# A change to a kernel

A Trainium2 kernel in Tile. Each change is traced through the code before it is run; then its result is given, and at the end why.

## The inputs

From the reference program:

~~~python
D_MODEL = 2048
BATCH = 1
SEQ = 256
DEPTH = 1
MIX_WIDTH = D_MODEL
MLA_V = 128
MLA_HEADS = (MIX_WIDTH // 2) // MLA_V
MLA_NOPE = 128
MLA_ROPE = 64
MLA_QK = MLA_NOPE + MLA_ROPE
Q_LORA = D_MODEL // 4
KV_LORA = D_MODEL // 4
DIFF_V = 128
DIFF_HEADS = (MIX_WIDTH - MLA_HEADS * MLA_V) // DIFF_V
DIFF_QK = 64
DIFF_ROT = DIFF_QK // 4
ROPE_THETA = 500000.0
D_FF = -(-8 * D_MODEL // (3 * 256)) * 256
Q_BLOCK = 128
EPS = 1e-6
IN_SPLITS = (Q_LORA, KV_LORA, MLA_ROPE,
             DIFF_HEADS * 2 * DIFF_QK, DIFF_HEADS * 2 * DIFF_QK, DIFF_HEADS * DIFF_V)
IN_COLS = sum(IN_SPLITS)
kernel_name = "hybrid_mla_diffattn_parallel_heads"
_drawn_inputs = setup_inputs
def setup_inputs(seed: int = 0) -> dict:
    key = jax.random.key(seed)
    ks = jax.random.split(key, 24)
    f = jnp.float32
    def nrm(k, shape, fan_in):
        return jax.random.normal(k, shape, f) * (fan_in ** -0.5)
    def gain(k, n):
        return 1.0 + 0.02 * jax.random.normal(k, (DEPTH, n), f)
    return {
        "x": jax.random.normal(ks[0], (BATCH, SEQ, D_MODEL), f),
        "attn_norm": gain(ks[1], D_MODEL),
        "w_in": nrm(ks[2], (DEPTH, D_MODEL, IN_COLS), D_MODEL),
        "q_latent_norm": gain(ks[3], Q_LORA),
        "w_q_up": nrm(ks[4], (DEPTH, Q_LORA, MLA_HEADS * MLA_QK), Q_LORA),
        "kv_latent_norm": gain(ks[5], KV_LORA),
        "w_kv_up": nrm(ks[6], (DEPTH, KV_LORA, MLA_HEADS * (MLA_NOPE + MLA_V)), KV_LORA),
        "mla_q_norm": gain(ks[7], MLA_QK),
        "mla_k_norm": gain(ks[8], MLA_QK),
        "mla_out_norm": gain(ks[9], MLA_V),
        "diff_q_norm": gain(ks[10], DIFF_QK),
        "diff_k_norm": gain(ks[11], DIFF_QK),
        "lambda_q1": 0.1 * jax.random.normal(ks[12], (DEPTH, DIFF_QK), f),
        "lambda_k1": 0.1 * jax.random.normal(ks[13], (DEPTH, DIFF_QK), f),
        "lambda_q2": 0.1 * jax.random.normal(ks[14], (DEPTH, DIFF_QK), f),
        "lambda_k2": 0.1 * jax.random.normal(ks[15], (DEPTH, DIFF_QK), f),
        "diff_out_norm": gain(ks[16], DIFF_V),
        "w_o": nrm(ks[17], (DEPTH, MIX_WIDTH, D_MODEL), MIX_WIDTH),
        "ffn_norm": gain(ks[18], D_MODEL),
        "w_gate": nrm(ks[19], (DEPTH, D_MODEL, D_FF), D_MODEL),
        "w_up": nrm(ks[20], (DEPTH, D_MODEL, D_FF), D_MODEL),
        "w_down": nrm(ks[21], (DEPTH, D_FF, D_MODEL), D_FF),
    }
def setup_inputs(seed=0):
    import zlib
    import numpy as np
    out = dict(_drawn_inputs(seed))
    spreads = {}
    factors = {'q_latent_norm': 5.683,
     'kv_latent_norm': 3.675,
     'mla_q_norm': 5.163,
     'mla_k_norm': 5.074,
     'mla_out_norm': 4.485,
     'diff_q_norm': 5.651,
     'diff_k_norm': 6.211,
     'lambda_q2': 8.0,
     'diff_out_norm': 6.033,
     'ffn_norm': 4.86}
    for name, (base, spread) in spreads.items():
        noise = np.random.default_rng([zlib.crc32(name.encode()), seed]).standard_normal(out[name].shape)
        drawn = base * np.exp(spread * noise) if base else spread * noise
        out[name] = __import__('jax').numpy.asarray(drawn.astype(out[name].dtype))
    for name, factor in factors.items():
        out[name] = (out[name] * factor).astype(out[name].dtype)
    return out
~~~

## The kernel

This version passes the check below. Parts that the changes do not touch are left out, as marked.

~~~python
import math
from contextlib import ExitStack
import numpy as np
import concourse.bass as bass
import concourse.tile as tile
from concourse import mybir
F32 = mybir.dt.float32
F32R = mybir.dt.float32r
BF16 = mybir.dt.bfloat16
AF = mybir.ActivationFunctionType
ALU = mybir.AluOpType
AX = mybir.AxisListType
P = 128
S = 256
NT = S // P
D = 2048
DFF = 5632
H = 8
NOPE, ROPE, QK = 128, 64, 192
LORA = 512
DQK, DROT = 64, 16
THETA = 500000.0
EPS = 1e-6
LAMBDA_INIT = 0.8 - 0.6 * math.exp(-0.3 * 0)
NEG = -1e38
FFN_COLS = [1024, 1024, 1024, 1024, 1024, 512]
FFN_PARTS = [[0, 1], [2, 3], [4, 5]]
GROUPS = {"ckv": (D, 576), "cq": (D, 512), "dq": (D, 1024), "dk": (D, 1024), "dv": (D, 1024)}
# ... lines 29 to 33 left out
for _p, _gs in enumerate(FFN_PARTS):
    for _n in range(2):
        GROUPS[f"down{_p}{_n}"] = (sum(FFN_COLS[g] for g in _gs), 1024)
def blocks_of(cols):
    n = -(-cols // 512)
    return [(i * (cols // n), cols // n) for i in range(n)]
GC = {}
# ... lines 41 to 48 left out
NG = _at
CC = {}
# ... lines 51 to 54 left out
NCST = _at
def body(ctx, tc, a):
    nc = tc.nc
    act, dve, pool, pe = nc.scalar, nc.vector, nc.gpsimd, nc.tensor
    const = ctx.enter_context(tc.tile_pool(name="const", bufs=1))
    wsp = ctx.enter_context(tc.tile_pool(name="wsp", bufs=4))
    outer = ctx.enter_context(tc.tile_pool(name="outer", bufs=1))
    wraw = ctx.enter_context(tc.tile_pool(name="wraw", bufs=3))
    small = ctx.enter_context(tc.tile_pool(name="small", bufs=4))
    psA = ExitStack()
    ps = psA.enter_context(tc.tile_pool(name="ps", bufs=1, space=bass.MemoryType.PSUM))
    G = const.tile([P, NG], F32, name="G")
    cst = const.tile([P, NCST], F32, name="cst")
    def g(name, i=None):
        lo, hi = GC[name]
        return G[:, lo:hi] if i is None else G[:, lo + i : lo + i + 1]
    def c(name):
        lo, hi = CC[name]
        return cst[:, lo:hi]
    ident = c("id")
    rot = [0]
    banks = {"at": 1, "acc": 0, "free": 0}
    def bank(kind):
        own = banks["at"] if kind == "acc" else 1 - banks["at"]
        i = 4 * own + banks[kind] % 4
        banks[kind] += 1
        return banks["ps"].tile([P, 512], F32, name="acc" if kind == "acc" else "tr", tag=f"p{i}")
    def change_over():
        banks["at"] ^= 1
        banks["acc"] = banks["free"] = 0
    def acc_tile(wide):
        if "ps" in banks:
            return bank("acc")
        tag, n = "acc", 4
        if wide:
            if rot[0] % 6 >= 4:
                tag, n = "sc", 2
            rot[0] += 1
        return ps.tile([P, 512], F32, name="acc", tag=tag, bufs=n)
    def tr_tile():
        if "ps" in banks:
            return bank("free")
        return ps.tile([P, 512], F32, name="tr", tag="tr", bufs=2)
    def sc_tile():
        return ps.tile([P, 512], F32, name="sc", tag="sc", bufs=2)
    def stream(name, lhs, evac, bg=(), wide=False, pre=None, by=None, defer=False, last=False):
        k, cols = GROUPS[name]
        blocks = blocks_of(cols)
        src = a["w_" + name].rearrange("(t p) f -> t p f", p=P)
        nkc = k // P
        acc = [[acc_tile(wide) for _ in blocks] for _ in range(NT)]
        bg = list(bg)
        slots = NT * (by or nkc)
        done = [0]
        def chunk(parts, tts, blks):
            for tt in tts:
                for kc, hi, lo in parts:
                    xh, xl = lhs(kc, tt)
                    for b0, bn in blks:
                        o = acc[tt][b0 // bn][:, :bn]
                        pe.matmul(o, lhsT=xh, rhs=hi[:, b0 : b0 + bn], start=kc == 0, stop=False)
                        pe.matmul(o, lhsT=xh, rhs=lo[:, b0 : b0 + bn], start=False, stop=False)
                    for b0, bn in blks:
                        o = acc[tt][b0 // bn][:, :bn]
                        pe.matmul(o, lhsT=xl, rhs=hi[:, b0 : b0 + bn], start=False, stop=kc == nkc - 1)
                    upto = len(bg) * min(NT * kc + tt + 1, slots) // slots
                    while done[0] < upto:
                        bg[done[0]]()
                        done[0] += 1
        for t in range(nkc // 2):
            raw = wraw.tile([P, 2, 1024], F32, name="raw")
            wt = src[t].rearrange("p (j f) -> p j f", j=2)
            if pre:
                pre(t, lambda j: nc.sync.dma_start(out=raw[:, j : j + 1, :cols], in_=wt[:, j : j + 1]))
            if not pre or t:
                nc.sync.dma_start(out=raw[:, :, :cols], in_=wt)
            parts = []
            for j in range(2):
                hi = wsp.tile([P, 1024], F32R, name="whi")
                lo = wsp.tile([P, 1024], F32R, name="wlo")
                act.copy(out=hi[:, :cols], in_=raw[:, j, :cols])
                dve.tensor_tensor(
                    out=lo[:, :cols], in0=raw[:, j, :cols], in1=hi[:, :cols].bitcast(F32), op=ALU.subtract
                )
                parts.append((2 * t + j, hi, lo))
                if not (last and t == nkc // 2 - 1):
                    chunk(parts, range(NT), blocks)
                    parts = []
            for tt in range(NT if parts else 0):
                for b in range(len(blocks)):
                    chunk(parts, [tt], [blocks[b]])
                    evac(tt, b, *blocks[b], acc[tt][b][:, : blocks[b][1]])
        if last:
            return None
        if "ps" in banks:
            change_over()
        def finish():
            for tt in range(NT):
                for b, (b0, bn) in enumerate(blocks):
                    evac(tt, b, b0, bn, acc[tt][b][:, :bn])
        if defer:
            return finish
        finish()
    def stream7(name, lhs, order, sums, evac, bg=(), by=2, early=None):
        src = a["w_" + name].rearrange("(t p) f -> t p f", p=P)
        F = ffn["F"]
        bg = list(bg)
        done = [0, 0]
        final = [t for t in order if t in sums][-1]
        lasts = {i: order[-1] if i in (2, 3, 4, 8) else final for i in range(1, 9)}
        assert order[0] not in sums and order[-1] not in sums
        p = {}
        def background():
            done[1] += 1
            while done[0] < min(len(bg), len(bg) * done[1] // (4 * by)):
                bg[done[0]]()
                done[0] += 1
        def product(i, t, parts):
            first = i not in p
            if first:
                p[i] = bank("acc" if i in (2, 3, 4, 8) else "free")
            n = 3 * len(parts)
            k = 0
            for xh, xl, wh, wl in parts:
                for x, w in ((xh, wh), (xh, wl), (xl, wh)):
                    k += 1
                    pe.matmul(p[i], lhsT=x, rhs=w, start=first and k == 1, stop=t == lasts[i] and k == n)
        def cut(hi, lo, in_):
            act.copy(out=hi, in_=in_)
            dve.tensor_tensor(out=lo, in0=in_, in1=hi.bitcast(F32), op=ALU.subtract)
        def pieces():
            return [wsp.tile([P, 1024], F32R, name=n) for n in ("whi", "wlo")]
        def seven(t, raw):
            th = [F.tile([P, 1024], F32R, name=f"th{i}") for i in range(2)]
            tl = [F.tile([P, 1024], F32R, name=f"tl{i}") for i in range(2)]
            b1, b2 = pieces(), pieces()
            T = F.tile([P, 1024], F32, name="T")
# ... lines 192 to 203 left out
            S = [(sums[t][0][:, i], sums[t][1][:, i]) for i in range(4)]
            k1, k2 = 2 * t, 2 * t + 1
            def of(ops, half):
                return tuple(x[:, 512 * half : 512 * half + 512] for x in ops)
            for i, x, w in (
                (1, lhs(k1, 0), of(b1, 0)),
                (2, lhs(k2, 0), of(b2, 0)),
                (3, S[3], of(b2, 1)),
                (5, S[0], of((th[0], tl[0]), 0)),
                (7, S[2], of((th[0], tl[0]), 1)),
                (6, S[1], of((th[1], tl[1]), 0)),
                (4, lhs(k2, 1), of((th[1], tl[1]), 1)),
            ):
                product(i, t, [(*x, *w)])
                if i in (2, 5, 7, 4):
                    background()
        def eight(t, raw):
            w = []
            for j in range(2):
                w.append(pieces())
                cut(*w[j], raw[:, j])
            def part(i, j):
                tt, half = {2: (0, 0), 3: (0, 1), 4: (1, 0), 8: (1, 1)}[i]
                return (*lhs(2 * t + j, tt), *(v[:, 512 * half : 512 * half + 512] for v in w[j]))
            if t != order[-1]:
                for j in range(2):
                    for i in (2, 3, 4, 8):
                        product(i, t, [part(i, j)])
                        if i in (3, 8):
                            background()
            else:
                for i in (2, 3, 4, 8):
                    product(i, t, [part(i, j) for j in range(2)])
                    background()
        u = {}
        for t in order:
            raw = wraw.tile([P, 2, 1024], F32, name="raw")
            nc.sync.dma_start(out=raw, in_=src[t].rearrange("p (j f) -> p j f", j=2))
            if t in sums:
                seven(t, raw)
            else:
                eight(t, raw)
            if t == final:
                u = {i: F.tile([P, 512], F32, name="ev", bufs=6) for i in (2, 3, 4, 8)}
                act.copy(out=u[2], in_=p[1])
                for o, b, x in ((3, 6, 2), (4, 7, 3), (8, 5, 4), (3, 5, 3)):
                    dve.tensor_tensor(out=u[o], in0=p[b], in1=u[x], op=ALU.add)
                for i, tt, b in ((2, 0, 0), (4, 1, 0), (8, 1, 1), (3, 0, 1)) if early else ():
                    early(tt, b, u[i])
        assert done[0] == len(bg)
        change_over()
        for i, tt, b in ((2, 0, 0), (3, 0, 1), (4, 1, 0), (8, 1, 1)):
            evac(tt, b, p[i], u[i])
    def sums7(name, hi, lo):
        F = ffn["F"]
        parts = [F.tile([P, 4, P], F32R, name=name + x) for x in "hl"]
        def f():
            h = F.tile([P, 2, S], F32, name="h", tag="ev", bufs=6)
            c = F.tile([P, 4, P], F32, name="hc", tag="ev", bufs=6)
            dve.tensor_tensor(out=h, in0=hi.bitcast(F32), in1=lo.bitcast(F32), op=ALU.add)
            a11, a12, a21, a22 = h[:, 0, :P], h[:, 1, :P], h[:, 0, P:], h[:, 1, P:]
            for o, in0, in1, op in (
                (0, a21, a22, ALU.add), (2, a11, a21, ALU.subtract),
                (1, c[:, 0], a11, ALU.subtract), (3, a12, c[:, 1], ALU.subtract),
            ):
                dve.tensor_tensor(out=c[:, o], in0=in0, in1=in1, op=op)
            act.copy(out=parts[0], in_=c)
            dve.tensor_tensor(out=parts[1], in0=c, in1=parts[0].bitcast(F32), op=ALU.subtract)
        return parts, f
    def rstd_of(ss, n, r):
        shape = list(r.shape)
        dve.tensor_scalar(out=ss, in0=ss, scalar1=1.0 / n, scalar2=EPS, op0=ALU.mult, op1=ALU.add)
        e = neghalf
        for d in shape[1:-1]:
            e = e.unsqueeze(1)
        pool.tensor_tensor(out=r, in0=ss, in1=e.to_broadcast(shape), op=ALU.pow)
        return r
    def rstd_tile(name, shape):
        return small.tile(shape, F32, name=name, tag=name, bufs=1)
    def nop():
        pass
    def both(f, h):
        def run():
            f()
            h()
        return run
    flip = [0]
    def copy(out, in_, scale=None):
        flip[0] ^= 1
        if flip[0]:
            act.activation(out=out, in_=in_, func=AF.Copy, scale=1.0 if scale is None else scale)
        elif scale is None:
            dve.tensor_copy(out=out, in_=in_)
        else:
            dve.tensor_scalar(out=out, in0=in_, scalar1=scale, scalar2=None, op0=ALU.mult)
    def split(hi, lo, in_, gain):
        act.activation(out=hi, in_=in_, func=AF.Copy, scale=gain)
        dve.scalar_tensor_tensor(
            out=lo, in0=in_, scalar=gain, in1=hi.bitcast(F32), op0=ALU.mult, op1=ALU.subtract
        )
    neghalf = const.tile([P, 1], F32, name="neghalf")
    pool.memset(neghalf, -0.5)
    warm = const.tile([P, 1], F32, name="warm")
    act.activation(out=warm, in_=neghalf, func=AF.Exp)
    zeros = wsp.tile([P, 512], BF16, name="zeros", tag="wlo")
    dve.memset(zeros, 0.0)
    idle = tr_tile()
    for _ in range(10):
        pe.matmul(idle, lhsT=zeros[:, :P], rhs=zeros, start=True, stop=True)
    A = ExitStack()
    att = A.enter_context(tc.tile_pool(name="att", bufs=1))
    def nat8(name):
        return att.tile([P, NT, 1024], F32, name=name, tag="nat8", bufs=3)
    def nat4(name):
        return att.tile([P, NT, 512], F32, name=name, tag="nat4", bufs=2)
    def squares():
        return att.tile([P, 512], F32, name="sq", tag="sq", bufs=2)
    xth = [outer.tile([P, 8, S], F32R, name=f"xth{i}", tag=f"xth{i}") for i in range(2)]
    xtl = [outer.tile([P, 8, S], F32R, name=f"xtl{i}", tag=f"xtl{i}") for i in range(2)]
    xt = [att.tile([P, n], F32, name=f"xt{i}", tag="nat8", bufs=3) for i, n in enumerate((16 + 6 * S, 8 * S, 2 * S))]
    def x_at(kc):
        i, k0 = (0, 0) if kc < 6 else (1, 6) if kc < 14 else (2, 14)
        at = (16 if i == 0 else 0) + (kc - k0) * S
        return xt[i], at
    def x_load(kc, n):
        tile_, at = x_at(kc)
        lead = 16 if kc == 0 else 0
        nc.sync.dma_start(
            out=tile_[:, at - lead : at + n * S], in_=a["xT"][:, 16 + kc * S - lead : 16 + (kc + n) * S]
        )
    def x_piece(t, first_raw):
# ... lines 335 to 340 left out
        for kc in (2 * t, 2 * t + 1):
            if t == 0:
                x_load(kc, 1)
                first_raw(kc)
            tile_, at = x_at(kc)
            split(xth[kc // 8][:, kc % 8], xtl[kc // 8][:, kc % 8], tile_[:, at : at + S], xt[0][:, kc : kc + 1])
    def x_lhs(kc, tt):
        sl = slice(tt * P, (tt + 1) * P)
        return xth[kc // 8][:, kc % 8, sl], xtl[kc // 8][:, kc % 8, sl]
    x_v = a["x"].rearrange("(t p) d -> p t d", p=P)
    rx = small.tile([P, NT], F32, name="rx", bufs=1)
    ssx4 = small.tile([P, NT, 2], F32, name="ssx4", bufs=1)
    xn = {}
    def xn_load(q):
        def f():
            xn[q] = nat8("xn")
            nc.scalar.dma_start(out=xn[q], in_=x_v[:, :, q * 1024 : (q + 1) * 1024])
        return f
    def x_stat(q):
        def f():
            for tt in range(NT):
                junk = att.tile([P, 1024], BF16, name="junk", tag="sq", bufs=2)
                act.activation(out=junk, in_=xn[q][:, tt], func=AF.Square, accum_out=ssx4[:, tt, q : q + 1])
        return f
    rx2 = small.tile([P, NT], F32, name="rx2", bufs=1)
    def x_rstd():
        ssx = small.tile([P, NT], F32, name="ssx", bufs=1)
        dve.tensor_reduce(out=ssx, in_=ssx4, axis=AX.X, op=ALU.add)
        rstd_of(ssx, D, rx)
    def norms():
        dve.tensor_tensor(out=rx2, in0=rx, in1=rx, op=ALU.mult)
        lkv[3]()
        lq[3]()
    def scales():
        lkv[4]()
        lq[4]()
    mask = const.tile([P, 2 * P], BF16, name="mask")
    gqk = const.tile([P, 1], F32, name="gqk")
    gd = const.tile([P, 1], F32, name="gd")
    dout = const.tile([P, 1], F32, name="dout")
    neglam = const.tile([P, 1], F32, name="neglam")
    tabs = {}
    def make_constants():
        pool.memset(mask[:, :P], 0.0)
        dve.tensor_copy(out=mask[:, P:], in_=c("mask"))
        dve.tensor_tensor(out=gqk, in0=g("mq"), in1=g("mk"), op=ALU.mult)
# ... lines 387 to 391 left out
        lp = small.tile([P, 2, 64], F32, name="lp", bufs=1)
        dve.tensor_tensor(out=lp[:, 0], in0=g("lq1"), in1=g("lk1"), op=ALU.mult)
        dve.tensor_tensor(out=lp[:, 1], in0=g("lq2"), in1=g("lk2"), op=ALU.mult)
        ls = small.tile([P, 2], F32, name="ls", bufs=1)
        dve.tensor_reduce(out=ls, in_=lp, axis=AX.X, op=ALU.add)
        le = small.tile([P, 2], F32, name="le", bufs=1)
# ... lines 398 to 400 left out
    def make_tables(*names):
        def f():
            for name in names:
                make_table(name)
        def make_table(name):
# ... lines 406 to 408 left out
            C = const.tile([P, NT, r], F32, name="C" + name)
            T = const.tile([P, NT, r], F32, name="T" + name)
# ... lines 411 to 421 left out
    def rope(x, name, tt, n, r):
        C, T = tabs[name]
        h = r // 2
        t1, t2 = (squares()[:, : n * r].rearrange("p (n r) -> p n r", r=r) for _ in range(2))
        dve.tensor_tensor(out=t1, in0=x, in1=C[:, tt].unsqueeze(1).to_broadcast([P, n, r]), op=ALU.mult)
        dve.tensor_tensor(
            out=t2[:, :, :h], in0=x[:, :, h:], in1=T[:, tt, :h].unsqueeze(1).to_broadcast([P, n, h]), op=ALU.mult
        )
        dve.tensor_tensor(
            out=t2[:, :, h:], in0=x[:, :, :h], in1=T[:, tt, h:].unsqueeze(1).to_broadcast([P, n, h]), op=ALU.mult
        )
        dve.tensor_tensor(out=x, in0=t1, in1=t2, op=ALU.add)
# ... lines 434 to 448 left out
    def evac_scaled(dst, r=None):
        def f(tt, b, b0, bn, acc):
            copy(dst[:, tt, b0 : b0 + bn], acc, None if r is None else r[:, tt : tt + 1])
        return f
    lat = {}
    def latent(name, x, gain):
        ss = small.tile([P, NT], F32, name="ss" + name, bufs=1)
        T = outer.tile([P, 2, 4, S], F32R, name="T" + name, tag="T" + name)
# ... lines 457 to 459 left out
        def stat():
            for tt in range(NT):
                sq = squares()
                act.activation(out=sq[:, :LORA], in_=x[:, tt, :LORA], func=AF.Square, accum_out=ss[:, tt : tt + 1])
        def norm():
            dve.tensor_tensor(out=ss, in0=ss, in1=rx2, op=ALU.mult)
            rstd_of(ss, LORA, r)
        def scale():
            dve.tensor_tensor(out=r, in0=r, in1=rx, op=ALU.mult)
            dve.tensor_tensor(out=r2, in0=r, in1=r, op=ALU.mult)
        def tr(i):
            def f():
                t = tr_tile().rearrange("p (j s) -> p j s", j=2)
                for j in range(2):
                    for tt in range(NT):
                        cc = 2 * i + j
                        pe.transpose(
                            out=t[:, j, tt * P : (tt + 1) * P], in_=x[:, tt, cc * P : (cc + 1) * P], identity=ident
                        )
                for j in range(2):
                    cc = 2 * i + j
                    split(T[:, 0, cc], T[:, 1, cc], t[:, j], g(gain, cc))
            return f
        return [stat, tr(0), tr(1), norm, scale]
    def lat_lhs(name):
        def f(kc, tt):
            T = lat[name][0]
            sl = slice(tt * P, (tt + 1) * P)
            return T[:, 0, kc, sl], T[:, 1, kc, sl]
        return f
    kr = att.tile([P, NT, ROPE], F32, name="kr")
    sskp = small.tile([P, NT], F32, name="sskp", bufs=1)
    def kpe():
        for tt in range(NT):
            sl = slice(LORA, LORA + ROPE)
            act.activation(out=kr[:, tt], in_=ckvn[:, tt, sl], func=AF.Copy, scale=rx[:, tt : tt + 1])
            sq = squares()
            act.activation(out=sq[:, :ROPE], in_=kr[:, tt], func=AF.Square, accum_out=sskp[:, tt : tt + 1])
            rope(kr[:, tt : tt + 1], "mk", tt, 1, ROPE)
# ... lines 499 to 502 left out
    kn, vn = nat8("kn"), outer.tile([P, NT, 1024], F32, name="vn", tag="low0")
    qn, qr = nat8("qn"), nat4("qr")
    k8 = nat4("k8")
    qTn = att.tile([P, H, S], F32, name="qTn")
    qTr = att.tile([P, H // 2, S], F32, name="qTr")
    kTn = att.tile([P, H, S], F32, name="kTn")
    kTr = att.tile([P, H // 2, S], F32, name="kTr")
    def late(f):
        return lambda *z: f()(*z)
    def heads_T(dst, x, gain, i):
        def f():
            t = tr_tile().rearrange("p (j s) -> p j s", j=2)
            for j in range(2):
                for tt in range(NT):
                    hh = 2 * i + j
                    pe.transpose(
                        out=t[:, j, tt * P : (tt + 1) * P], in_=x[:, tt, hh * P : (hh + 1) * P], identity=ident
                    )
            copy(dst[:, 2 * i : 2 * i + 2], t, gain)
        return f
    def k_prep():
        rk = {}
        def stat(tt):
            def f():
                ss = small.tile([P, H], F32, name="ssk")
                sumsq(ss, kn[:, tt], H)
                dve.tensor_scalar(
                    out=ss, in0=ss, scalar1=lat["ckv"][2][:, tt : tt + 1], scalar2=sskp[:, tt : tt + 1],
                    op0=ALU.mult, op1=ALU.add,
                )
                r = rstd_of(ss, QK, rstd_tile(f"rk{tt}", [P, H]))
                rk[tt] = r
            return f
        def scale(tt):
            def f():
                r = rk[tt]
                rl = rstd_tile(f"rkl{tt}", [P, H])
                dve.tensor_scalar(out=rl, in0=r, scalar1=lat["ckv"][1][:, tt : tt + 1], scalar2=None, op0=ALU.mult)
                v = kn[:, tt].rearrange("p (h d) -> p h d", h=H)
                dve.tensor_tensor(out=v, in0=v, in1=rl.unsqueeze(2).to_broadcast([P, H, NOPE]), op=ALU.mult)
                dve.tensor_tensor(
                    out=k8[:, tt].rearrange("p (h d) -> p h d", h=H),
                    in0=kr[:, tt].unsqueeze(1).to_broadcast([P, H, ROPE]),
                    in1=r.unsqueeze(2).to_broadcast([P, H, ROPE]),
                    op=ALU.mult,
                )
# ... lines 549 to 555 left out
    def q_prep():
        def stat0(tt):
            def f():
                ssq[tt] = small.tile([P, H], F32, name=f"ssq{tt}", bufs=1)
                sumsq(ssq[tt], qn[:, tt], H)
            return f
        def stat(tt):
            def f():
                ss = ssq[tt]
                s2 = small.tile([P, H], F32, name="ssq2")
                sumsq(s2, qr[:, tt], H)
                dve.tensor_tensor(out=ss, in0=ss, in1=s2, op=ALU.add)
                dve.tensor_scalar(out=ss, in0=ss, scalar1=lat["cq"][2][:, tt : tt + 1], scalar2=None, op0=ALU.mult)
                sq_mla[tt] = rstd_of(ss, QK, rstd_tile(f"rq{tt}", [P, H]))
            return f
        def turn(tt):
            def f():
                r = sq_mla[tt]
                dve.tensor_scalar(
                    out=r, in0=r, scalar1=lat["cq"][1][:, tt : tt + 1], scalar2=QK**-0.5, op0=ALU.mult, op1=ALU.mult
                )
                rope(qr[:, tt].rearrange("p (h d) -> p h d", h=H), "mq", tt, H, ROPE)
            return f
# ... lines 579 to 589 left out
    sums = {n: att.tile([P, NT, H], F32, name="sums" + n) for n in ("m", "d")}
# ... lines 591 to 608 left out
    def softmax(t, scale, out, total):
        m = small.tile([P, NT], F32, name="m", bufs=6)
# ... lines 611 to 622 left out
        b = small.tile([P, NT], F32, name="b", bufs=6)
# ... lines 624 to 632 left out
    def transposed(p, dst):
        t = tr_tile()
        for i in range(3):
            pe.transpose(out=t[:, i * P : (i + 1) * P], in_=p[:, i * P : (i + 1) * P], identity=ident)
        copy(dst, t[:, : 3 * P])
    def attend(pT, v, h, dst):
        o = tr_tile()
        vh = slice(h * P, (h + 1) * P)
        pe.matmul(o[:, :P], lhsT=pT[:, :P], rhs=v[:, 0, vh], start=True, stop=True)
        pe.matmul(o[:, P : 2 * P], lhsT=pT[:, P : 2 * P], rhs=v[:, 0, vh], start=True, stop=False)
        pe.matmul(o[:, P : 2 * P], lhsT=pT[:, 2 * P : 3 * P], rhs=v[:, 1, vh], start=False, stop=True)
        copy(dst[:, :, vh], o[:, : 2 * P].rearrange("p (t d) -> p t d", t=NT))
    def probs():
        return att.tile([P, 3 * P], F32, name="p", tag="p", bufs=4)
    def mla_pair(g2):
# ... lines 648 to 666 left out
        def second():
            for h in heads:
                pT = att.tile([P, 3 * P], F32, name="pT", tag="pT", bufs=2)
                transposed(st[h], pT)
                st[h] = pT
        def third():
            for h in heads:
                attend(st[h], vn, h, onat["m"])
        return first, second, third
    def skewed(heads):
        n = len(heads[0])
        out = []
        for i in range(len(heads) + n - 1):
            at = [heads[i - k][k] if 0 <= i - k < len(heads) else None for k in range(n)]
            first = [f for f in (at[0], at[n - 1]) if f]
            out += [both(*first)] if len(first) == 2 else first
            out += [f for f in at[n - 2 : 0 : -1] if f]
        return out
    def o_prep(n, gain, tags):
        fac = {}
        def stat(i):
            def f():
                hs = slice(4 * i, 4 * i + 4)
                ss = small.tile([P, NT, 4], F32, name="sso")
                for tt in range(NT):
                    sumsq(ss[:, tt], onat[n][:, tt, 512 * i : 512 * i + 512], 4)
                r = small.tile([P, NT, 4], F32, name="ro")
                dve.reciprocal(out=r, in_=sums[n][:, :, hs])
                dve.tensor_tensor(out=ss, in0=ss, in1=r, op=ALU.mult)
                dve.tensor_tensor(out=ss, in0=ss, in1=r, op=ALU.mult)
                fac[i] = rstd_of(ss, P, rstd_tile(f"fo{n}{i}", [P, NT, 4])), r
            return f
        def scale(i):
            def f():
                f2, r = fac[i]
                dve.tensor_tensor(out=f2, in0=f2, in1=r, op=ALU.mult)
                for tt in range(NT):
                    v = onat[n][:, tt, 512 * i : 512 * i + 512].rearrange("p (h d) -> p h d", h=4)
                    dve.tensor_tensor(
                        out=v, in0=v, in1=f2[:, tt].unsqueeze(2).to_broadcast([P, 4, P]), op=ALU.mult
                    )
            return f
        def tr(i):
            def f():
                if i == 0:
                    oth[n] = outer.tile([P, H, S], F32R, name="oth" + n, tag=tags[0])
                    otl[n] = outer.tile([P, H, S], F32R, name="otl" + n, tag=tags[1])
                t = tr_tile().rearrange("p (j s) -> p j s", j=2)
                for j in range(2):
                    for tt in range(NT):
                        hh = 2 * i + j
                        pe.transpose(
                            out=t[:, j, tt * P : (tt + 1) * P],
                            in_=onat[n][:, tt, hh * P : (hh + 1) * P],
                            identity=ident,
                        )
                split(oth[n][:, 2 * i : 2 * i + 2], otl[n][:, 2 * i : 2 * i + 2], t, gain)
            return f
        return [stat(0), scale(0), tr(0), tr(1), stat(1), scale(1), tr(2), tr(3)]
    dqT = outer.tile([P, H, S], F32, name="dqT", tag="low1")
    dkT = att.tile([P, H, S], F32, name="dkT")
    sq_diff = [None, None]
    def diff_prep(name, x, dst):
        is_q = name == "dq"
        rd = {}
        def stat(tt):
            def f():
                ss = small.tile([P, 2 * H], F32, name="ssd")
                sumsq(ss, x[:, tt], 2 * H)
                rd[tt] = rstd_of(ss, DQK, rstd_tile(f"r{name}{tt}", [P, 2 * H]))
            return f
        def turn(tt):
            def f():
                r = rd[tt]
                v = x[:, tt].rearrange("p (n d) -> p n d", d=DQK)
                if is_q:
                    dve.tensor_scalar(out=r, in0=r, scalar1=DQK**-0.5, scalar2=None, op0=ALU.mult)
                    sq_diff[tt] = r
                else:
                    dve.tensor_tensor(out=v, in0=v, in1=r.unsqueeze(2).to_broadcast([P, 2 * H, DQK]), op=ALU.mult)
                rope(v[:, :, :DROT], name, tt, 2 * H, DROT)
            return f
        return [stat(0), stat(1), turn(0), turn(1), *[heads_T(dst, x, gd if is_q else None, i) for i in range(4)]]
    dqn = nat8("dqn")
    onat["m"] = nat8("onm")
    mla = skewed([mla_pair(i) for i in range(H // 2)])
    stream("dq", x_lhs, evac_scaled(dqn, rx), bg=[*qp[2:4], nop, both(*qp[6:8]), qp[4], qp[5], nop, both(*qp[8:10]), nop, both(*qp[10:]), *mla[:7]])
    dkn = nat8("dkn")
    dqp, om = diff_prep("dq", dqn, dqT), o_prep("m", g("mout"), ("Tckv", "Tcq"))
    bg = [*dqp[:2], mla[7], *dqp[2:4], *mla[8:], om[0], om[4], nop, both(*dqp[4:6]), om[1], om[5], nop, both(*dqp[6:])]
    bg += [nop, both(*om[2:4]), nop, nop]
    stream("dk", x_lhs, evac_scaled(dkn, rx), bg=bg)
    dpT = [att.tile([P, 4, 3 * P], F32, name=f"dpT{i}", tag=("qTn", "kTn")[i]) for i in range(2)]
    s1 = att.tile([P, NT, H], F32, name="s1")
    def diff_head(h):
        st = {}
        def both():
            ts = [sc_tile() for _ in range(2)]
            scores([(ts[m], [(dqT[64 * m : 64 * m + 64, h], dkT[64 * m : 64 * m + 64, h])]) for m in range(2)])
            for m in range(2):
                p = st[m] = probs()
                tot = sums["d"] if m == 0 else s1
                i = 2 * h + m
                softmax(ts[m], [sq_diff[tt][:, i : i + 1] for tt in range(NT)], p, [tot[:, tt, h : h + 1] for tt in range(NT)])
        def second():
            p0, p1 = st[0], st[1]
            r1 = small.tile([P, NT], F32, name="r1", bufs=6)
            dve.reciprocal(out=r1, in_=s1[:, :, h])
            dve.scalar_tensor_tensor(
                out=r1, in0=r1, scalar=neglam, in1=sums["d"][:, :, h], op0=ALU.mult, op1=ALU.mult
            )
            for qb in range(NT):
                sl = slice(P * qb, P * (2 * qb + 1))
                dve.scalar_tensor_tensor(
                    out=p0[:, sl], in0=p1[:, sl], scalar=r1[:, qb : qb + 1], in1=p0[:, sl], op0=ALU.mult, op1=ALU.add
                )
        def third():
            transposed(st[0], dpT[h // 4][:, h % 4])
        return both, second, third
    dvn = outer.tile([P, NT, 1024], F32, name="dvn", tag="xtl1")
    diff = skewed([diff_head(h) for h in range(H)])
    dkp = diff_prep("dk", dkn, dkT)
    stream("dv", x_lhs, evac_scaled(dvn, rx), bg=[*dkp[:2], nop, nop, nop, dkp[2], nop, nop, dkp[3], nop, both(*om[6:8]), nop, nop, nop, nop, nop, nop, nop, both(*dkp[4:6]), nop, both(*dkp[6:]), *diff[:-1]])
    onat["d"] = nat8("ond")
    def diff_av(h):
        return lambda: attend(dpT[h // 4][:, h % 4], dvn, h, onat["d"])
    def o_lhs(kc, tt):
        n = "m" if kc < H else "d"
        sl = slice(tt * P, (tt + 1) * P)
        return oth[n][:, kc % H, sl], otl[n][:, kc % H, sl]
    ss2 = small.tile([P, NT, 4], F32, name="ss2", bufs=1)
    ffn = {}
    def open_ffn():
        A.close()
        F = ffn["F"] = ctx.enter_context(tc.tile_pool(name="F", bufs=1))
        x2 = ffn["x2"] = F.tile([P, NT, D], F32, name="x2")
        nc.scalar.dma_start(out=x2, in_=x_v)
    def o_evac(n):
        def f(tt, b, b0, bn, acc):
            F, x2 = ffn["F"], ffn["x2"]
            sl = slice(n * 1024 + b0, n * 1024 + b0 + bn)
            dve.tensor_tensor(out=x2[:, tt, sl], in0=acc, in1=x2[:, tt, sl], op=ALU.add)
            junk = F.tile([P, 512], F32, name="junk", tag="ev", bufs=6)
            act.activation(out=junk, in_=x2[:, tt, sl], func=AF.Square, accum_out=ss2[:, tt, 2 * n + b : 2 * n + b + 1])
        return f
    od = o_prep("d", dout, ("xth0", "xtl0"))
    def h_prep(n):
        def tr(i):
            def f():
                t = tr_tile().rearrange("p (j s) -> p j s", j=2)
                for j in range(2):
                    for tt in range(NT):
                        kc = 8 * n + 2 * i + j
                        pe.transpose(
                            out=t[:, j, tt * P : (tt + 1) * P], in_=x2[:, tt, kc * P : (kc + 1) * P], identity=ident
                        )
                for j in range(2):
                    kc = 2 * i + j
                    split(hth[n][:, kc], htl[n][:, kc], t[:, j], g("ffn", 8 * n + kc))
            return f
        return [tr(i) for i in range(4)]
    av = [diff_av(h) for h in range(H)]
    bg = [nop, both(*av[:2]), diff[-1], nop, both(*av[2:4]), od[0], nop, both(*av[4:6]), od[1], nop, both(*av[6:]), od[4], both(*od[2:4]), od[5], nop, both(*od[6:])]
    stream("o0", o_lhs, o_evac(0), bg=[*bg, open_ffn], by=8)
    F, x2 = ffn["F"], ffn["x2"]
    hth = [outer.tile([P, 8, S], F32R, name="hth0", tag="low0"), outer.tile([P, 8, S], F32R, name="hth1", tag="xth1")]
    htl = [outer.tile([P, 8, S], F32R, name="htl0", tag="low1"), outer.tile([P, 8, S], F32R, name="htl1", tag="xtl1")]
    h_sums, f_sums, make_h = {}, {}, []
    for t in (2, 4, 6):
        sl = slice(2 * t % 8, 2 * t % 8 + 2)
        h_sums[t], f = sums7(f"h{t}", hth[t // 4][:, sl], htl[t // 4][:, sl])
        make_h.append(f)
    psA.close()
    banks["ps"] = ctx.enter_context(tc.tile_pool(name="ps8", bufs=1, space=bass.MemoryType.PSUM))
    stream("o1", o_lhs, o_evac(1), bg=[nop, both(*h_prep(0)[:2]), nop, both(*h_prep(0)[2:]), make_h[0]], wide=True)
    ssf = small.tile([P, NT], F32, name="ssf", bufs=1)
    dve.tensor_reduce(out=ssf, in_=ss2, axis=AX.X, op=ALU.add)
    rf = rstd_of(ssf, D, rstd_tile("rf", [P, NT]))
    for f in h_prep(1):
        f()
    def h_lhs(kc, tt):
        sl = slice(tt * P, (tt + 1) * P)
        return hth[kc // 8][:, kc % 8, sl], htl[kc // 8][:, kc % 8, sl]
    out_v = a["out"].rearrange("(t p) d -> p t d", p=P)
    for part, gs in enumerate(FFN_PARTS):
        fh = [outer.tile([P, 8, S], F32R, name=f"fh{i}", tag=("Tckv", "Tcq")[i]) for i in range(2)]
        fl = [outer.tile([P, 8, S], F32R, name=f"fl{i}", tag=("xth0", "xtl0")[i]) for i in range(2)]
        at = 0
        bg, make_f = [] if part else make_h[1:], []
        for gi in gs:
            held = {}
            def gate_evac(tt, b, b0, bn, acc):
                t = held[tt, b] = F.tile([P, 512], F32, name="sg", bufs=4)
                act.activation(out=t, in_=acc, func=AF.Silu, scale=rf[:, tt : tt + 1])
            def up_evac(tt, b, b0, bn, acc):
                t = held[tt, b]
                dve.scalar_tensor_tensor(
                    out=t, in0=acc, scalar=rf[:, tt : tt + 1], in1=t, op0=ALU.mult, op1=ALU.mult
                )
            def ff_T(tt, b, t, c0):
                def f():
                    p = tr_tile()
                    for j in range(4):
                        pe.transpose(out=p[:, j * P : (j + 1) * P], in_=t[:, j * P : (j + 1) * P], identity=ident)
                    pv = p.rearrange("p (j s) -> p j s", j=4)
                    sl = slice(tt * P, (tt + 1) * P)
                    hi = fh[c0 // 8][:, c0 % 8 : c0 % 8 + 4, sl]
                    act.copy(out=hi, in_=pv)
                    dve.tensor_tensor(
                        out=fl[c0 // 8][:, c0 % 8 : c0 % 8 + 4, sl], in0=pv, in1=hi.bitcast(F32), op=ALU.subtract
                    )
                return f
            def gate_add(tt, b, acc, u):
                t = held[tt, b] = F.tile([P, 512], F32, name="sg", bufs=4)
                dve.tensor_tensor(out=t, in0=acc, in1=u, op=ALU.add)
                act.activation(out=t, in_=t, func=AF.Silu, scale=rf[:, tt : tt + 1])
            def up_add(tt, b, acc, u):
                dve.tensor_tensor(out=u, in0=acc, in1=u, op=ALU.add)
                up_evac(tt, b, 0, 0, u)
            if FFN_COLS[gi] == 1024:
                stream7(f"gate{gi}", h_lhs, range(8), h_sums, gate_add, bg=bg)
                stream7(f"up{gi}", h_lhs, range(8), h_sums, up_add, bg=make_f, by=8)
                make_f = []
            else:
                stream(f"gate{gi}", h_lhs, gate_evac, bg=bg, wide=True)
                stream(f"up{gi}", h_lhs, up_evac, bg=make_f, wide=True)
                make_f = []
            if gi == gs[0]:
                for t in (1, 3):
                    f_sums[t], f = sums7(f"f{t}", fh[0][:, 2 * t : 2 * t + 2], fl[0][:, 2 * t : 2 * t + 2])
                    make_f.append(f)
            bg = []
            for b in range(FFN_COLS[gi] // 512):
                bg += [nop, both(*(ff_T(tt, b, held[tt, b], at // P + 4 * b) for tt in range(NT)))]
            at += FFN_COLS[gi]
        def f_lhs(kc, tt):
            sl = slice(tt * P, (tt + 1) * P)
            return fh[kc // 8][:, kc % 8, sl], fl[kc // 8][:, kc % 8, sl]
        for n in range(2):
            def down_evac(tt, b, b0, bn, acc):
                sl = slice(n * 1024 + b0, n * 1024 + b0 + bn)
                dve.tensor_tensor(out=x2[:, tt, sl], in0=acc, in1=x2[:, tt, sl], op=ALU.add)
                if part == len(FFN_PARTS) - 1:
                    nc.sync.dma_start(out=out_v[:, tt, sl], in_=x2[:, tt, sl])
            def down_early(tt, b, u):
                sl = slice(n * 1024 + 512 * b, n * 1024 + 512 * b + 512)
                dve.tensor_tensor(out=x2[:, tt, sl], in0=u, in1=x2[:, tt, sl], op=ALU.add)
            def down_add(tt, b, acc, u):
                down_evac(tt, b, 512 * b, 512, acc)
            if part == len(FFN_PARTS) - 1 and n == 1:
                stream(f"down{part}{n}", f_lhs, down_evac, last=True)
            else:
                order = [0, 2, 1, 4, 3, 5, 6, 7][: GROUPS[f"down{part}{n}"][0] // 256]
                stream7(f"down{part}{n}", f_lhs, order, f_sums, down_add, bg=() if n else bg, early=down_early)
def _tables():
    pos = np.arange(S, dtype=np.float32)
    cst = np.zeros((P, NCST), np.float32)
    def put(name, v):
        cst[:, CC[name][0] : CC[name][1]] = v
    put("id", np.eye(P, dtype=np.float32))
    put("mask", np.where(np.arange(P)[None, :] <= np.arange(P)[:, None], 0.0, NEG))
    for cn, sn, r in (("cm", "sm", ROPE), ("cd", "sd", DROT)):
        freqs = np.float32(1.0) / np.power(np.float32(THETA), np.arange(0, r, 2, dtype=np.float32) / np.float32(r))
        ang = (pos[:, None] * freqs[None, :].astype(np.float32)).astype(np.float32)
        cos, sin = np.cos(ang), np.sin(ang)
        both = lambda u, v: np.concatenate([u, v], 1).reshape(NT, P, r).transpose(1, 0, 2).reshape(P, NT * r)
        put(cn, both(cos, cos))
        put(sn, both(-sin, sin))
    rot = (np.arange(P) % DQK < DROT)[:, None]
    put("m16", np.where(rot, 0.0, 1.0))
    put("n16", np.where(rot, 1.0, 0.0))
    return cst
def _packed(w, cols):
    w = w[:, cols]
    k, n = w.shape
    return np.ascontiguousarray(w.reshape(k // 256, 2, P, n).transpose(0, 2, 1, 3)).reshape(k // 2, 2 * n)
def _laid_out(i):
# ... lines 944 to 947 left out
    G = np.zeros((P, NG), np.float32)
    def put(name, v):
        G[:, GC[name][0] : GC[name][1]] = v
# ... lines 951 to 968 left out
    w = np.asarray(i["w_in"])[0]
    arrays["w_ckv"] = _packed(w, slice(LORA, 2 * LORA + ROPE))
    arrays["w_cq"] = _packed(w, slice(0, LORA))
    at = 2 * LORA + ROPE
    for n in ("dq", "dk", "dv"):
        arrays["w_" + n] = _packed(w, slice(at, at + 1024))
        at += 1024
    w = np.asarray(i["w_q_up"])[0].reshape(LORA, H, QK)
    arrays["w_qn"] = _packed(w[:, :, :NOPE].reshape(LORA, -1), slice(None))
    arrays["w_qr"] = _packed(w[:, :, NOPE:].reshape(LORA, -1), slice(None))
    w = np.asarray(i["w_kv_up"])[0].reshape(LORA, H, NOPE + P)
    arrays["w_kup"] = _packed(w[:, :, :NOPE].reshape(LORA, -1), slice(None))
    arrays["w_vup"] = _packed(w[:, :, NOPE:].reshape(LORA, -1), slice(None))
    w = np.asarray(i["w_o"])[0]
    for n in range(2):
        arrays[f"w_o{n}"] = _packed(w, slice(n * 1024, (n + 1) * 1024))
    at = 0
    wg, wu = np.asarray(i["w_gate"])[0], np.asarray(i["w_up"])[0]
    for gi, cols in enumerate(FFN_COLS):
        arrays[f"w_gate{gi}"] = _packed(wg, slice(at, at + cols))
        arrays[f"w_up{gi}"] = _packed(wu, slice(at, at + cols))
        at += cols
    w = np.asarray(i["w_down"])[0]
    at = 0
    for p, gs in enumerate(FFN_PARTS):
        rows = sum(FFN_COLS[gi] for gi in gs)
        for n in range(2):
            arrays[f"w_down{p}{n}"] = _packed(w[at : at + rows], slice(n * 1024, (n + 1) * 1024))
        at += rows
    return arrays
def kernel(**inputs):
    import concourse.bacc as _bacc
    from concourse.bass_utils import run_bass_kernel_spmd as _run
    arrays = _laid_out(inputs)
    nc = _bacc.Bacc("TRN2", target_bir_lowering=False, num_devices=1)
    aps = {
        n: nc.dram_tensor(f"in_{n}", v.shape, mybir.dt.from_np(v.dtype), kind="ExternalInput").ap()
        for n, v in arrays.items()
    }
    aps["out"] = nc.dram_tensor("out_0", (S, D), F32, kind="ExternalOutput").ap()
# ... lines 1009 to 1014 left out
~~~

## The check

Each version is built for the chip and then run in the instruction-level simulator with its race detector on. The run must end, and the outputs must be finite and agree with the reference within bounds. A version can fail by a data race, a semaphore race, a deadlock, NaN or inf, wrong values, a read of memory that it has not written, or a refusal by the build. The simulator fills memory that was never written with NaN and refuses most reads of bytes that still belong to an earlier tile. Tile gives a tile its slot at its first write; tiles of one tag take their slots in the order in which the code first writes them, while other ready work may be reordered; a deadlock over slots is found when the kernel is built.

## Change 1, to the kernel above

~~~diff
--- before.py
+++ after.py
@@ -155,7 +155,9 @@
         if defer:
             return finish
         finish()
-    def stream7(name, lhs, order, sums, evac, bg=(), by=2, early=None):
+    def add_to(out, in_):
+        pool.dma_start(out=out, in_=in_, accum_op=ALU.add)
+    def stream7(name, lhs, order, sums, evac, bg=(), by=2, early=None, keep=False):
         src = a["w_" + name].rearrange("(t p) f -> t p f", p=P)
         F = ffn["F"]
         bg = list(bg)
@@ -235,7 +237,7 @@
                 for i in (2, 3, 4, 8):
                     product(i, t, [part(i, j) for j in range(2)])
                     background()
-        u = {}
+        U = None
         for t in order:
             raw = wraw.tile([P, 2, 1024], F32, name="raw")
             nc.sync.dma_start(out=raw, in_=src[t].rearrange("p (j f) -> p j f", j=2))
@@ -244,22 +246,27 @@
             else:
                 eight(t, raw)
             if t == final:
-                u = {i: F.tile([P, 512], F32, name="ev", bufs=6) for i in (2, 3, 4, 8)}
-                act.copy(out=u[2], in_=p[1])
-                for o, b, x in ((3, 6, 2), (4, 7, 3), (8, 5, 4), (3, 5, 3)):
-                    dve.tensor_tensor(out=u[o], in0=p[b], in1=u[x], op=ALU.add)
-                for i, tt, b in ((2, 0, 0), (4, 1, 0), (8, 1, 1), (3, 0, 1)) if early else ():
-                    early(tt, b, u[i])
+                U = [F.tile([P, 1024], F32, name="ev", bufs=2) for _ in range(NT)]
+                u = {2: U[0][:, :512], 3: U[0][:, 512:], 4: U[1][:, :512], 8: U[1][:, 512:]}
+                for o, b in ((2, 1), (3, 6), (4, 7), (8, 5)):
+                    act.copy(out=u[o], in_=p[b])
+                for o, x in ((3, 2), (4, 3), (3, 8), (8, 4)):
+                    add_to(u[o], u[x])
+                if early:
+                    early(U)
         assert done[0] == len(bg)
         change_over()
+        t = [F.tile([P, 1024], F32, name="sg", tag=tag, bufs=3 if tag == "sg" else 1) for tag in ("sg", "sg" if keep else "T")]
         for i, tt, b in ((2, 0, 0), (3, 0, 1), (4, 1, 0), (8, 1, 1)):
-            evac(tt, b, p[i], u[i])
+            act.copy(out=t[tt][:, 512 * b : 512 * b + 512], in_=p[i])
+        return [evac(tt, t[tt], U[tt]) for tt in range(NT)]
     def sums7(name, hi, lo):
         F = ffn["F"]
         parts = [F.tile([P, 4, P], F32R, name=name + x) for x in "hl"]
         def f():
-            h = F.tile([P, 2, S], F32, name="h", tag="ev", bufs=6)
-            c = F.tile([P, 4, P], F32, name="hc", tag="ev", bufs=6)
+            hc = F.tile([P, 1024], F32, name="hc", tag="T")
+            h = hc[:, :512].rearrange("p (j s) -> p j s", j=2)
+            c = hc[:, 512:].rearrange("p (j s) -> p j s", j=4)
             dve.tensor_tensor(out=h, in0=hi.bitcast(F32), in1=lo.bitcast(F32), op=ALU.add)
             a11, a12, a21, a22 = h[:, 0, :P], h[:, 1, :P], h[:, 0, P:], h[:, 1, P:]
             for o, in0, in1, op in (
@@ -806,7 +813,7 @@
             F, x2 = ffn["F"], ffn["x2"]
             sl = slice(n * 1024 + b0, n * 1024 + b0 + bn)
             dve.tensor_tensor(out=x2[:, tt, sl], in0=acc, in1=x2[:, tt, sl], op=ALU.add)
-            junk = F.tile([P, 512], F32, name="junk", tag="ev", bufs=6)
+            junk = F.tile([P, 1024], F32, name="junk", tag="ev", bufs=2)[:, :512]
             act.activation(out=junk, in_=x2[:, tt, sl], func=AF.Square, accum_out=ss2[:, tt, 2 * n + b : 2 * n + b + 1])
         return f
     od = o_prep("d", dout, ("xth0", "xtl0"))
@@ -856,13 +863,14 @@
         for gi in gs:
             held = {}
             def gate_evac(tt, b, b0, bn, acc):
-                t = held[tt, b] = F.tile([P, 512], F32, name="sg", bufs=4)
-                act.activation(out=t, in_=acc, func=AF.Silu, scale=rf[:, tt : tt + 1])
+                t = held[tt] = F.tile([P, 1024], F32, name="sg", bufs=3)
+                act.activation(out=t[:, :512], in_=acc, func=AF.Silu, scale=rf[:, tt : tt + 1])
+            def times(tt, t, in_):
+                dve.scalar_tensor_tensor(
+                    out=t, in0=in_, scalar=rf[:, tt : tt + 1], in1=t, op0=ALU.mult, op1=ALU.mult
+                )
             def up_evac(tt, b, b0, bn, acc):
-                t = held[tt, b]
-                dve.scalar_tensor_tensor(
-                    out=t, in0=acc, scalar=rf[:, tt : tt + 1], in1=t, op0=ALU.mult, op1=ALU.mult
-                )
+                times(tt, held[tt][:, :bn], acc)
             def ff_T(tt, b, t, c0):
                 def f():
                     p = tr_tile()
@@ -876,28 +884,29 @@
                         out=fl[c0 // 8][:, c0 % 8 : c0 % 8 + 4, sl], in0=pv, in1=hi.bitcast(F32), op=ALU.subtract
                     )
                 return f
-            def gate_add(tt, b, acc, u):
-                t = held[tt, b] = F.tile([P, 512], F32, name="sg", bufs=4)
-                dve.tensor_tensor(out=t, in0=acc, in1=u, op=ALU.add)
-                act.activation(out=t, in_=t, func=AF.Silu, scale=rf[:, tt : tt + 1])
-            def up_add(tt, b, acc, u):
-                dve.tensor_tensor(out=u, in0=acc, in1=u, op=ALU.add)
-                up_evac(tt, b, 0, 0, u)
+            def gate_add(tt, t, u):
+                held[tt] = t
+                add_to(t, u)
+                return lambda: act.activation(out=t, in_=t, func=AF.Silu, scale=rf[:, tt : tt + 1])
+            def up_add(tt, t, u):
+                add_to(u, t)
+                g1 = held[tt]
+                return lambda: times(tt, g1, u)
             if FFN_COLS[gi] == 1024:
-                stream7(f"gate{gi}", h_lhs, range(8), h_sums, gate_add, bg=bg)
-                stream7(f"up{gi}", h_lhs, range(8), h_sums, up_add, bg=make_f, by=8)
+                silu = stream7(f"gate{gi}", h_lhs, range(8), h_sums, gate_add, bg=bg, by=3, keep=True)
+                make_f = [nop, nop, nop, nop, *silu, nop, nop, nop, *make_f, nop, nop]
+                bg = [nop] * 5 + stream7(f"up{gi}", h_lhs, range(8), h_sums, up_add, bg=make_f, by=6)
                 make_f = []
             else:
                 stream(f"gate{gi}", h_lhs, gate_evac, bg=bg, wide=True)
                 stream(f"up{gi}", h_lhs, up_evac, bg=make_f, wide=True)
-                make_f = []
+                bg, make_f = [], []
             if gi == gs[0]:
                 for t in (1, 3):
                     f_sums[t], f = sums7(f"f{t}", fh[0][:, 2 * t : 2 * t + 2], fl[0][:, 2 * t : 2 * t + 2])
                     make_f.append(f)
-            bg = []
             for b in range(FFN_COLS[gi] // 512):
-                bg += [nop, both(*(ff_T(tt, b, held[tt, b], at // P + 4 * b) for tt in range(NT)))]
+                bg += [nop, both(*(ff_T(tt, b, held[tt][:, 512 * b : 512 * b + 512], at // P + 4 * b) for tt in range(NT)))]
             at += FFN_COLS[gi]
         def f_lhs(kc, tt):
             sl = slice(tt * P, (tt + 1) * P)
@@ -906,18 +915,20 @@
             def down_evac(tt, b, b0, bn, acc):
                 sl = slice(n * 1024 + b0, n * 1024 + b0 + bn)
                 dve.tensor_tensor(out=x2[:, tt, sl], in0=acc, in1=x2[:, tt, sl], op=ALU.add)
+                nc.sync.dma_start(out=out_v[:, tt, sl], in_=x2[:, tt, sl])
+            def down_early(U):
+                for tt in range(NT):
+                    add_to(x2[:, tt, n * 1024 : n * 1024 + 1024], U[tt])
+            def down_add(tt, t, u):
+                sl = slice(n * 1024, n * 1024 + 1024)
+                add_to(x2[:, tt, sl], t)
                 if part == len(FFN_PARTS) - 1:
-                    nc.sync.dma_start(out=out_v[:, tt, sl], in_=x2[:, tt, sl])
-            def down_early(tt, b, u):
-                sl = slice(n * 1024 + 512 * b, n * 1024 + 512 * b + 512)
-                dve.tensor_tensor(out=x2[:, tt, sl], in0=u, in1=x2[:, tt, sl], op=ALU.add)
-            def down_add(tt, b, acc, u):
-                down_evac(tt, b, 512 * b, 512, acc)
+                    pool.dma_start(out=out_v[:, tt, sl], in_=x2[:, tt, sl])
             if part == len(FFN_PARTS) - 1 and n == 1:
                 stream(f"down{part}{n}", f_lhs, down_evac, last=True)
             else:
                 order = [0, 2, 1, 4, 3, 5, 6, 7][: GROUPS[f"down{part}{n}"][0] // 256]
-                stream7(f"down{part}{n}", f_lhs, order, f_sums, down_add, bg=() if n else bg, early=down_early)
+                stream7(f"down{part}{n}", f_lhs, order, f_sums, down_add, bg=() if n else bg, by=3, early=down_early)
 def _tables():
     pos = np.arange(S, dtype=np.float32)
     cst = np.zeros((P, NCST), np.float32)
~~~

### Trace

1. The hunks in order.
 - `add_to` is new: an accumulating DMA on the Pool queue. `stream7` gains `keep`.
 - At `final`, six 2 KiB `ev` tiles become two 4 KiB `ev` tiles `U`; the vector adds become four Activation copies and four accumulating DMAs.
 - At the end of `stream7`, the four accumulator banks are copied into two 4 KiB tiles of tag `sg` (3 slots) or `T`; `evac` is then called per `tt` and its results are returned.
 - `sums7` takes `h` and `c` from one tile of tag `T`. `junk` takes 4 KiB of `ev`.
 - `gate_evac`, `up_evac`, `gate_add` and `up_add` use `held[tt]`. The SiLU and the product become closures run later as background.
 - `by` becomes 3 for the gates, 6 for the ups and 3 for the downs; the `bg` lists get longer.
 - `down_early` and `down_add` accumulate into `x2` by DMA; the output store goes to the Pool queue or stays on sync.

2. Space in pool F. Before: `ev` 6 × 2 KiB and `sg` 4 × 2 KiB, 20 KiB per partition. After: `ev` 2 × 4 KiB and `sg` 3 × 4 KiB, again 20 KiB. `T` remains one 4 KiB slot. The total does not grow.

3. Is the accumulation legal on this queue? `pool.dma_start(out=out, in_=in_, accum_op=ALU.add)` is issued from GpSimd, and the Trainium skill's DMA page ties per-element accumulation to SWDGE. Every operand is F32 in SBUF. Copies out of PSUM are done by `act.copy`, so no DMA or Pool operand is in PSUM.

4. Is the sum the same? Before: u2=p1, u3=p6+p1, u4=p7+p6+p1, u8=p5+u4, then u3+=p5. Now the copies give u2=p1, u3=p6, u4=p7, u8=p5. Then u3+=u2 gives p6+p1; u4+=u3 gives p7+p6+p1; u3+=u8 reads u8 while it is still p5; u8+=u4 gives p5+p7+p6+p1. All four match. That DMA page warns that accumulating DMAs on the same bytes must be separated by a completion wait. Both accumulations into `u[3]` name the same tile, so Tile records a write-after-write and inserts that wait.

5. Slots of `sg`, `T` and `ev`. A gate with `keep=True` takes two `sg` slots and holds them through `up`; `up` takes the third plus `T`. `up_add` reads the `T` tile by `add_to(u, t)`, issued before the next `seven`. The next gate takes `sg` only at its end, after all its background is traced. Its `U` is taken at t = 6, after `times` has read the old `U`. In the gate, 11 items over 12 calls put `times` (indices 5 and 6) at 11·7//12 = 6 and 11·8//12 = 7, both at t = 1. No cycle arises here.

6. Background of `up`. With `make_f` holding two sums there are 4+2+3+2+2 = 13 items over 24 calls. The SiLUs run by call 12, the sums by call 21, and `up_add`'s product runs in the following stream. `hc` takes tag `T` between uses by `seven` (its body is partly left out). The assertion `done[0] == len(bg)` holds, since 32 calls exceed 24.

7. Which PSUM banks does the gate's background use? `ff_T` calls `tr_tile()`, which returns `bank("free")`, that is `p{i}` with `i = 4 * own + banks[kind] % 4`. The pool has `bufs=1`, so there are four such slots. `product` takes the same kind for i in {1, 5, 6, 7}: `bank("acc" if i in (2, 3, 4, 8) else "free")`. Those four tiles stay open from the first member of `sums` until the `act.copy` after `final`. So every `ff_T` has to be traced before the first `seven` or after the sums are copied out at `final`, or it shares the rotation with open sums.

8. When did it run before? `by=2` gave 8 calls over 4 items `[nop, both, nop, both]`: `both` at calls 4 and 8. `eight` makes 4 calls per t, so these fell at the ends of t = 0 and t = 1. `h_sums` has keys 2, 4, 6, so `seven` first runs at t = 2. The transposes were over by then.

9. When does it run now, in gate1 of part 0? `bg` is `[nop] * 5`, two `times`, then `nop, both, nop, both`: 11 items, with `both` at indices 8 and 10. `by=3` gives `11 * done[1] // 12`. Call 8: 7. Call 9: 8 (a nop). Call 10: 110 // 12 = 9, so index 8 runs. Call 12: 11, so index 10 runs. Calls 9 to 12 all belong to t = 2, the first `seven`.

10. `seven(2)` by hand, with f the free count (`change_over` made it 0, and no `free` bank is asked for in t = 0 or 1).
 - product 1: f=0, slot 0, opened.
 - product 2, an acc bank; call 9, a nop.
 - product 3, an acc bank; product 5: f=1, slot 1, opened; call 10: `ff_T` for both `tt`: f=2 and f=3, slots 2 and 3.
 - product 7: f=4, slot 0. Slot 0 belongs to `p[1]`, which is still open.
 - product 6: f=5, slot 1, which belongs to open `p[5]`.
 - call 12: f=6 and 7, slots 2 and 3, free again after the first transposes.

11. What frees slot 0? `p[1]` is also written by product 1 at t = 4 and t = 6 and read by `act.copy(out=u[o], in_=p[b])` after `final` = 6. In code order product 7 of t = 2 stands before all of these and waits on them.

12. Could reordering of ready work escape it? Product 1 of t = 4 and 6 needs only `b1` and `lhs`, so it might run ahead and free slot 0. Product 6 of t = 2, however, needs slot 1, hence `p[5]` closed, hence product 5 at t = 6 reading `th[0]` and `tl[0]` of t = 6. `th1` has one slot, and its t = 2 tile is read by product 6 of t = 2, so t = 4's `th[1]` cannot be written until product 6 has run. `T` also has one slot per `seven`; if the left-out lines make `th[1]` from `T` or from what follows it, `T` of t = 4 stays held, and with it t = 6. Those lines are not printed, so this last link is inferred, but the inversion of slots 0 and 1 is fully printed.

13. Does any stream meet this earlier? gate0 has `bg = make_h[1:]`, two items, at calls 6 and 12; they use `T` and no PSUM bank. up0's background holds SiLUs and nops only. gate1 is first. down00 would repeat the pattern: its third entry t = 1 is a `seven`, with the same 11 items and `by=3`.

14. The remaining places. `down_add` accumulates the second part into `x2` after `down_early` on the same bytes, which Tile orders. For the last part the store `out_v` follows on the Pool queue as a dependent read. `down_evac` now always stores, and it is used only by the final `stream`. In the 512-wide group `held[tt][:, :512]` is written by `gate_evac` before `ff_T` reads it. No fault there.

15. Weighing. The arithmetic, the legality of the DMA and the SBUF slots hold. The fault is that `by=3` with an 11-item list moves the transposes into the first `seven` of gate1, so products 7 and 6 ask for the banks of the open sums 1 and 5, which close only after later products behind them. The build should find this as a slot deadlock. The remaining doubt is an escape through reordering across the unprinted lines.

Verdict before the run: it deadlocks (chance of passing: 7 in 100).

### Result

The version deadlocked.

~~~text
DeadlockException: Deadlock detected!
Tile tr_4277 (needed by I-4278, InstMatmult from kernel.py::183) is waiting for a slot of tag 'p5' of pool 'ps8' (bufs=1); all of that tag's slots are held by tr_4255.
Tile T_4419 (needed by I-4420, InstTensorTensor from kernel.py::194) is waiting for a slot of tag 'T' (without tag= or offset=, a tile's tag is its name) of pool 'F' (bufs=1); all of that tag's slots are held by T_4342.
Tile th1_4335 (needed by I-4352, InstTensorCopy from kernel.py::185) is waiting for a slot of tag 'th1' (without tag= or offset=, a tile's tag is its name) of pool 'F' (bufs=1); all of that tag's slots are held by th1_4226.
Tile whi_4506 (needed by I-4508, InstTensorCopy from kernel.py::185) is waiting for a slot of tag 'whi' (without tag= or offset=, a tile's tag is its name) of pool 'wsp' (bufs=4); all of that tag's slots are held by whi_4377, whi_4381, whi_4464, whi_4468.
Tile raw_4576 (needed by I-4577, InstDMACopy from kernel.py::243) is waiting for a slot of tag 'raw' (without tag= or offset=, a tile's tag is its name) of pool 'wraw' (bufs=3); all of that tag's slots are held by raw_4409, raw_4504, raw_4542.
If the tiles on a line above must be live at the same time, raise bufs= for their tag or give some of them another tag.
  line 1020, in kernel: with tile.TileContext(nc) as tc:
~~~

## Trying a fix

Step 10 found it: `tr_4277`, product 6, wants `p5`, which `tr_4255`, open sum 5, holds. The `T`, `th1`, `whi` and `raw` lines likely queue behind it. Both `by=3` calls must again finish their transposes by call 8; this covers `down00`, `down10` and `down20` too.

~~~diff
--- before.py
+++ after.py
@@ -894,5 +894,5 @@
                 return lambda: times(tt, g1, u)
             if FFN_COLS[gi] == 1024:
-                silu = stream7(f"gate{gi}", h_lhs, range(8), h_sums, gate_add, bg=bg, by=3, keep=True)
+                silu = stream7(f"gate{gi}", h_lhs, range(8), h_sums, gate_add, bg=bg, by=2, keep=True)
                 make_f = [nop, nop, nop, nop, *silu, nop, nop, nop, *make_f, nop, nop]
                 bg = [nop] * 5 + stream7(f"up{gi}", h_lhs, range(8), h_sums, up_add, bg=make_f, by=6)
@@ -929,5 +929,5 @@
             else:
                 order = [0, 2, 1, 4, 3, 5, 6, 7][: GROUPS[f"down{part}{n}"][0] // 256]
-                stream7(f"down{part}{n}", f_lhs, order, f_sums, down_add, bg=() if n else bg, by=3, early=down_early)
+                stream7(f"down{part}{n}", f_lhs, order, f_sums, down_add, bg=() if n else bg, by=2, early=down_early)
 def _tables():
     pos = np.arange(S, dtype=np.float32)
~~~

With eleven items over eight calls, the products by `times` run at calls 5 and 6 and the transposes at 7 and 8, before any `seven`. Their four free banks bring the rotation back to slot 0. In `down20` the one transpose item runs at call 8. No tile grows. `make_h` moves to calls 4 and 8, ahead of its users. The remaining risk is a hidden race or slot fault among the accumulating DMAs, which the build never reached. Chance of passing: 83 in 100.

The patched version passed the check.

The run confirms that `by=2` at both calls clears the build and check; neither hunk was tested alone, nor was this version run on a chip. The patch cures the fault and gives up the wider spacing over 12 calls. The forecast's "which the build never reached" is too broad: all the `add_to` calls were traced, and gate0's stand before gate1; what had not been tried included the slots of the work behind the deadlock and the simulator's race check. "likely queue behind it" was a guess at left-out lines.

## Why change 1 failed

Each bank tag has one slot, as `bufs=1` in the code and the message say. A background item that takes free banks while the first `seven` is still opening its sums shifts the rotation. Here product 6 then comes round to open sum 5, which closes at t = 6 behind that product. An item before the first `seven`, or after the sums are copied out at `final`, does not do this. Before the change, `by=2` over four items kept the transposes ahead of t = 2.

On a chip. The build stops while the instructions are being ordered, so no program exists and nothing reaches a chip.

The trace in hindsight. Steps 9 and 10 decided it, and they hold: the transposes at calls 10 and 12, and product 6 landing on slot 1 of the open `p[5]`. The ids agree: 3 matmuls, 14 ids of two `ff_T`, and 4 of product 7 put the two tiles 22 apart, which is 4277 − 4255. Step 12 rested on left-out lines of `seven` for the link through `T`; the message supports it: the `T` of t = 6 waits for that of t = 4, and the next `th1` waits for the one that product 6 of t = 2 has still to read. So the `T` and `th1` lines are part of the cycle and do not merely queue behind it. Of the bank tags the message lists only `p5`, so slot 0 was likely freed by product 1 running ahead, the escape that step 12 allowed, and product 7 was not the block that step 15 took it for. Step 1 is also wrong in a count: at `final` the old code took four `ev` tiles, from six slots. Step 13's pattern in down00 was not reached as a separate failure; the patched version has `by` at 2 there.

To carry over. When a change alters the length of a background list or the number of calls it is spread over, recompute the call at which each bank-taking item runs, and check that no later request in the same rotation then comes round to an accumulator that is still open and that closes only behind that request.
